# A change to a kernel

A Trainium2 kernel in Tile for eight cores. Each change is traced through the code before it is run; then its result is given, and at the end why.

## The inputs

From the reference program:

~~~python
D_MODEL = 2048
BATCH = 1
SEQ = 256
DEPTH = 1
CHUNK = 64
D_MIX = D_MODEL
D_ATTN = D_MIX // 2
D_POOL = D_MIX - D_ATTN
HEAD_DIM = 128
N_HEADS = D_ATTN // HEAD_DIM
POOL_WINDOWS = (2, 4, 8, 16)
N_POOL_GROUPS = len(POOL_WINDOWS)
POOL_GROUP_DIM = D_POOL // N_POOL_GROUPS
D_FF = ((8 * D_MODEL // 3 + 127) // 128) * 128
Q_BLOCK = 128
N_MOD = 9
D_IN_PROJ = 3 * D_ATTN + N_HEADS + D_POOL
EPS = 1e-6
kernel_name = "hybrid_fox_pool_macaron_block"
_drawn_inputs = setup_float32
def setup_float32(seed: int = 0) -> dict:
    key = jax.random.key(0)
    ks = jax.random.split(key, 20)
    L = DEPTH
    return {
        "x": _nrm(ks[0], (BATCH, SEQ, D_MODEL), 1.0),
        "c": _nrm(ks[1], (BATCH, D_MODEL), 1.0),
        "w_ada": _nrm(ks[2], (L, D_MODEL, N_MOD * D_MODEL), 0.5 * D_MODEL ** -0.5),
        "b_ada": _nrm(ks[3], (L, N_MOD * D_MODEL), 0.02),
        "ffn1_norm_g": 1.0 + _nrm(ks[4], (L, D_MODEL), 0.05),
        "ffn1_w_in": _nrm(ks[5], (L, D_MODEL, 2 * D_FF), D_MODEL ** -0.5),
        "ffn1_w_out": _nrm(ks[6], (L, D_FF, D_MODEL), D_FF ** -0.5),
        "mix_norm_g": 1.0 + _nrm(ks[7], (L, D_MODEL), 0.05),
        "w_in": _nrm(ks[8], (L, D_MODEL, D_IN_PROJ), D_MODEL ** -0.5),
        "b_forget": jax.random.uniform(ks[9], (L, N_HEADS), jnp.float32, 1.0, 4.0),
        "q_norm_g": 1.0 + _nrm(ks[10], (L, HEAD_DIM), 0.05),
        "k_norm_g": 1.0 + _nrm(ks[11], (L, HEAD_DIM), 0.05),
        "pool_w": _nrm(ks[12], (L, N_POOL_GROUPS, POOL_GROUP_DIM, POOL_GROUP_DIM), POOL_GROUP_DIM ** -0.5),
        "pool_scale": 1.0 + _nrm(ks[13], (L, D_POOL), 0.1),
        "w_out": _nrm(ks[14], (L, D_MIX, D_MODEL), D_MIX ** -0.5),
        "ffn2_norm_g": 1.0 + _nrm(ks[15], (L, D_MODEL), 0.05),
        "ffn2_w_in": _nrm(ks[16], (L, D_MODEL, 2 * D_FF), D_MODEL ** -0.5),
        "ffn2_w_out": _nrm(ks[17], (L, D_FF, D_MODEL), D_FF ** -0.5),
        "final_norm_g": 1.0 + _nrm(ks[18], (D_MODEL,), 0.05),
    }
def setup_float32(seed=0):
    import zlib
    import numpy as np
    out = dict(_drawn_inputs(seed))
    spreads = {}
    factors = {'b_ada': 2.884,
     'ffn1_norm_g': 7.48,
     'mix_norm_g': 5.109,
     'q_norm_g': 8.0,
     'k_norm_g': 8.0,
     'pool_scale': 2.864,
     'ffn2_norm_g': 7.303}
    for name, (base, spread) in spreads.items():
        noise = np.random.default_rng([zlib.crc32(name.encode()), seed]).standard_normal(out[name].shape)
        drawn = base * np.exp(spread * noise) if base else spread * noise
        out[name] = __import__('jax').numpy.asarray(drawn.astype(out[name].dtype))
    for name, factor in factors.items():
        out[name] = (out[name] * factor).astype(out[name].dtype)
    return out
def setup_inputs():
    return {k: jnp.asarray(v).astype(jnp.bfloat16) for k, v in setup_float32(0).items()}
~~~

## The kernel

This version passes the check below.

~~~python
import concourse.bass as bass
from concourse import mybir
BF = mybir.dt.bfloat16
F32 = mybir.dt.float32
I32 = mybir.dt.int32
AF = mybir.ActivationFunctionType
ALU = mybir.AluOpType
AX = mybir.AxisListType
GROUPS = [list(range(8))]
FF = 688
EPS = 1e-6
NEG = -1.0e30
KT = [(0, 115), (115, 115), (230, 115), (345, 115), (460, 114), (574, 114)]
CB = [(0, 256), (256, 256), (512, 176)]
AG_GROUPS = [[0, 1], [2], [3, 4], [5], [6, 7], [8]]
def input_shard_spec():
    a = ("core_a", "core_b", "hbm")
    return {
        "c": (None, a),
        "w_ada": (None, a, None),
        "ffn1_w_out": (None, a, None),
        "ffn2_w_out": (None, a, None),
        "b_forget": (None, a),
    }
def kernel(tc, ins, outs):
    nc = tc.nc
    out = outs[0]
    V, A, T, P = nc.vector, nc.scalar, nc.tensor, nc.gpsimd
    pid = nc.sync.partition_id()
    grp = pid // 2
    vpid = nc.vector.partition_id()
    vgrp = vpid // 2
    def mm(o, l, r, start, stop):
        return T.matmul(o, l, r, start=start, stop=stop)
    with tc.sbuf_pool(name="const", bufs=1) as cp, tc.sbuf_pool(
        name="wts", bufs=1
    ) as wp, tc.sbuf_pool(name="act", bufs=1) as ap_, tc.psum_pool(
        name="ps", bufs=1
    ) as pp:
        def bank(i, shape=(128, 512), dt=F32, name="bk"):
            return pp.tile(list(shape), dt, name=f"{name}{i}", tag=f"b{i}", bufs=1)
        gall = cp.tile([36, 9, 512], BF, name="gall")
        gath = [gall[:, g[0] : g[-1] + 1, :] for g in AG_GROUPS]
        wfall = cp.tile([128, 8, 2, 8], BF, name="wfall")
        rs = [cp.tile([128, 2048], BF, name=f"rs{h}") for h in range(2)]
        hz = [cp.tile([128, 128, 16], BF, name=f"hz{h}") for h in range(2)]
        ofull = [hz[h][:].rearrange("p t k -> p (t k)").rearrange("p (r f) -> p r f", r=8) for h in range(2)]
        shared = [gall[:], wfall[:]] + [t[:] for t in rs + hz]
        coll = tc.collective(replica_groups=GROUPS, shared_outs=shared, sems=29)
        cc = coll.__enter__()
        nsem = [0]
        def send(dst, src, acquire=None, **pat):
            sem = cc.sems[nsem[0]]
            nsem[0] += 1
            inc = cc.remote_dma_broadcast_einops(dst, src, remote_sem=sem, **pat)
            cc.wait_inc(sem, inc, acquire=[acquire if acquire is not None else dst])
        man = tc.manual_schedule()
        man.__enter__()
        wdmas = []
        small = []
        def sync_after(d, inst, why):
            tc.add_manual_dep(
                d.ins,
                inst.ins.name,
                mybir.DependencyInfo(mybir.DependencyClass.Sync, mybir.DependencyReason.DATA),
                reason=why,
            )
        def wdma(o, i, rate=330.0, hold=None):
            d = nc.sync.dma_start(out=o, in_=i)
            n = 2
            for v in o.shape:
                n *= v
            ahead, j = 0.0, len(wdmas) - 1
            while j >= 0 and ahead < 2.4:
                ahead += wdmas[j][1]
                j -= 1
            if j >= 0:
                sync_after(d, wdmas[j][0], "queue depth")
            if hold is not None:
                sync_after(d, hold, "an exchange goes first")
            wdmas.append((d, n / rate / 1e3))
            if small and (len(wdmas) <= 8 or len(wdmas) > 30):
                nc.sync.dma_start(**small.pop(0))
            return d
        xin, zns = [], []
        def load_x(h):
            t = wp.tile([128, 2048], BF, name=f"x{h}", tag="wo", bufs=6)
            zns.append(wp.tile([128, 2048], BF, name=f"zn{h}", tag="wo", bufs=6))
            for q in range(1 + h):
                n = 2048 // (1 + h)
                nc.sync.dma_start(
                    out=t[:, q * n : q * n + n],
                    in_=ins["x"][0, h * 128 : h * 128 + 128, q * n : q * n + n],
                )
            xin.append(t)
        ada_src = ins["w_ada"][0].rearrange("(k p) n -> p k n", p=128)
        ada_w = {}
        def load_ada(c, hold=None):
            t = wp.tile([128, 2, 2048], BF, name="ada", bufs=3)
            for q in range(4):
                wdma(
                    t[:, :, q * 512 : q * 512 + 512],
                    ada_src[:, :, c * 2048 + q * 512 : c * 2048 + q * 512 + 512],
                    hold=None if q else hold,
                )
            ada_w[c] = t
        def load_win(name, hold=None, at=1):
            src = ins[name][0].rearrange("(k p) (two n) -> p k two n", p=128, two=2)
            ts = []
            for k in range(16):
                t = wp.tile([128, 2, FF], BF, name="win", bufs=16)
                for a in range(2):
                    wdma(t[:, a, :], src[:, k, a, bass.ds(pid * FF, FF)], hold=hold if k == at and a == 0 else None)
                ts.append(t)
            return ts
        def load_wo(name, hold=None):
            src = ins[name][0]
            ts = []
            for i, (o, n) in enumerate(KT):
                t = wp.tile([128, 2048], BF, name="wo", bufs=6)
                for q in range(2):
                    wdma(
                        t[0:n, q * 1024 : q * 1024 + 1024],
                        src[o : o + n, q * 1024 : q * 1024 + 1024],
                        hold=None if i or q else hold,
                    )
                ts.append(t)
            return ts
        cv = cp.tile([2, 128], BF, name="cv")
        A.dma_start(out=cv[:], in_=ins["c"][0, :].rearrange("(k p) -> k p", p=128))
        load_x(0)
        wf = cp.tile([128, 2, 8], BF, name="wf")
        small.append(
            dict(
                out=wf[:],
                in_=ins["w_in"][0, bass.ds(pid * 256, 256), 3072:3080].rearrange("(k p) n -> p k n", p=128),
            )
        )
        vecs = cp.tile([51, 128], BF, name="vecs")
        for i, n in enumerate(["ffn1_norm_g", "mix_norm_g", "ffn2_norm_g"]):
            small.append(dict(out=vecs[i * 16 : i * 16 + 16, :], in_=ins[n][0, :].rearrange("(k p) -> k p", p=128)))
        bsrc = ins["b_ada"][0, :].rearrange("(c a f) -> a c f", c=9, a=4)
        small.append(dict(out=gall[32:36, :, :], in_=bsrc[:, :, :]))
        small.append(dict(out=vecs[48:49, :], in_=ins["q_norm_g"][0:1, :]))
        small.append(dict(out=vecs[49:50, :], in_=ins["k_norm_g"][0:1, :]))
        small.append(dict(out=vecs[50:51, :], in_=ins["pool_scale"][0:1, bass.ds(pid * 128, 128)]))
        load_ada(0)
        load_ada(1)
        load_x(1)
        xo = ap_.tile([128, 2048], BF, name="y", bufs=2)
        small.append(
            dict(
                out=xo[0:32, :],
                in_=ins["x"][0].rearrange("(h r) d -> h r d", h=2)[:, bass.ds(pid * 16, 16), :],
            )
        )
        bfg = cp.tile([128, 1], BF, name="bfg")
        small.append(dict(out=bfg[:], in_=ins["b_forget"][0:1, 0:1].to_broadcast([128, 1])))
        gfin = cp.tile([128, 256], BF, name="gfin")
        vi = cp.tile([128, 128], F32, name="vi")
        P.iota(vi[:], [[1, 128]], base=0, channel_multiplier=-1, allow_small_or_imprecise_dtypes=True)
        ri = cp.tile([36, 1], I32, name="ri")
        P.iota(ri[:], [[0, 1]], base=0, channel_multiplier=1)
        fi = cp.tile([128, 128], F32, name="fi")
        P.iota(fi[:], [[1, 128]], base=1, channel_multiplier=0, allow_small_or_imprecise_dtypes=True)
        vm = cp.tile([128, 128], I32, name="vm")
        P.iota(vm[:], [[1, 128]], base=128, channel_multiplier=-1)
        bi = cp.tile([128, 128], F32, name="bi")
        P.iota(bi[:], [[1, 8], [0, 16]], base=0, channel_multiplier=0, allow_small_or_imprecise_dtypes=True)
        ident = cp.tile([128, 128], BF, name="ident")
        V.tensor_scalar(ident[:], vi[:], 0.0, None, op0=ALU.is_equal)
        rif = cp.tile([36, 1], F32, name="rif")
        V.tensor_scalar(ri[:], ri[:], 3, None, op0=ALU.bitwise_and)
        V.tensor_copy(rif[:], ri[:])
        sel4 = cp.tile([36, 4], BF, name="sel4")
        V.tensor_scalar(sel4[:], fi[0:36, 0:4], -1.0, rif[:, 0:1], op0=ALU.add, op1=ALU.is_equal)
        epsb = cp.tile([128, 1], F32, name="epsb")
        V.memset(epsb[:], EPS)
        mhalf = cp.tile([128, 16], F32, name="mhalf")
        V.memset(mhalf[:], -0.5)
        def rsqrt_n(dst, src, n):
            m = ap_.tile([128, 2], F32, name="msm", bufs=2)
            w = src.shape[1]
            V.tensor_scalar(m[:, 0:w], src, n * EPS, None, op0=ALU.add)
            P.tensor_tensor(dst, m[:, 0:w], mhalf[:, 0:w], op=ALU.pow)
        zT = [None, None]
        ssx = cp.tile([128, 2, 4], F32, name="ssx")
        def prep_x(h):
            ss = ssx[:, h, :]
            zn, x = zns[h], xin[h]
            if h:
                A.activation(zn[:], x[:], AF.Square, accum_out=ss[:, 2:3])
                rsqrt_n(ss[:, 3:4], ss[:, 2:3], 2048)
                return
            A.activation(zn[:, 0:1024], x[:, 0:1024], AF.Square, accum_out=ss[:, 0:1])
            V.scalar_tensor_tensor(
                zn[:, 1024:2048], x[:, 1024:2048], 1.0, x[:, 1024:2048],
                op0=ALU.mult, op1=ALU.mult, accum_out=ss[:, 1:2],
            )
            V.tensor_add(ss[:, 2:3], ss[:, 0:1], ss[:, 1:2])
            rsqrt_n(ss[:, 3:4], ss[:, 2:3], 2048)
            scale_x(0)
        def scale_x(h):
            for g in range(2):
                c = slice(g * 1024, g * 1024 + 1024)
                V.tensor_scalar(zns[h][:, c], xin[h][:, c], ssx[:, h, 3:4], 2048.0**0.5, op0=ALU.mult, op1=ALU.mult)
        wz = cp.tile([128, 512], BF, name="wz")
        V.memset(wz[:], 0.5)
        def warm(n, b):
            pw = bank(b, name="warm")
            for _ in range(n):
                mm(pw[:], ident[:], wz[:], True, True)
        def prep_T(h, banks):
            ts = [bank(b, (128, 8, 128), BF, "zT") for b in banks]
            for k in range(16):
                T.transpose(ts[k % 2][:, k // 2, :], zns[h][:, k * 128 : k * 128 + 128], ident[:])
            zT[h] = ts
        pc = bank(5, (128, 2), BF, "pc")
        T.transpose(pc[:], cv[:], ident[0:2, 0:2])
        cact = cp.tile([128, 2], F32, name="cact")
        A.activation(cact[:], pc[:], AF.Silu)
        cb = cp.tile([128, 2, 32], BF, name="cb")
        A.activation(cb[:], cact[:].unsqueeze(2).to_broadcast([128, 2, 32]), AF.Copy)
        warm(8, 2)
        prep_x(0)
        prep_T(0, (6, 7))
        parts = {}
        chunk_of = {c: (i, j) for i, g in enumerate(AG_GROUPS) for j, c in enumerate(g)}
        def ada_mm(c, b, later=False):
            i, j = chunk_of[c]
            if j == 0:
                parts[i] = cp.tile([128, 2, 512], BF, name="part", bufs=2)
            pa = bank(b, name="pa")
            for k in range(2):
                for a in range(4):
                    last = T.matmul(
                        pa[32 * a : 32 * a + 32, :],
                        cb[:, k, :],
                        ada_w[c][:, k, a * 512 : a * 512 + 512],
                        start=k == 0,
                        stop=k == 1,
                        tile_position=(0, 32 * a),
                    )
            def finish(eng=A):
                if eng is A:
                    d = A.activation(parts[i][:, j, :], pa[:], AF.Copy)
                else:
                    d = V.tensor_copy(parts[i][:, j, :], pa[:])
                if j == len(AG_GROUPS[i]) - 1:
                    send(
                        gath[i][0:32, :, :].rearrange("p c f -> p (c f)"),
                        parts[i][0:128:32, 0 : j + 1, :].rearrange("p c f -> p (c f)"),
                        acquire=gath[i][0:32, :, :],
                        repeat="R a f -> S (R a) f",
                    )
                return d
            if later:
                return finish
            d = finish(V if c == 0 else A)
            return d if c > 1 else last
        ada_mm(0, 0)
        warm(3, 2)
        last = ada_mm(1, 1)
        send(
            wfall[:].rearrange("p r k n -> p r (k n)"),
            wf[:].rearrange("p k n -> p (k n)"),
            acquire=wfall[:],
            repeat="R p f -> S p R f",
        )
        win1 = load_win("ffn1_w_in", hold=last)
        pv = bank(5, (128, 51), BF, "pv")
        T.transpose(pv[:], vecs[:], ident[0:51, 0:51])
        gcol = cp.tile([128, 51], F32, name="gcol")
        V.tensor_copy(gcol[:], pv[:])
        prep_x(1)
        modc = cp.tile([128, 9, 16], F32, name="modc")
        def mods(i, b):
            g = AG_GROUPS[i]
            pm = bank(b, (128, 3, 16), F32, "pm")
            for j, c in enumerate(g):
                for q in range(4):
                    mm(pm[:, j, q:16:4], gath[i][:, j, q * 128 : q * 128 + 128], sel4[:], True, True)
            for j, c in enumerate(g):
                if c % 3 == 0:
                    V.tensor_copy(modc[:, c, :], pm[:, j, :])
                elif c % 3 == 1:
                    s = c // 3
                    V.scalar_tensor_tensor(
                        modc[:, c, :], pm[:, j, :], 1.0, gcol[:, s * 16 : s * 16 + 16],
                        op0=ALU.add, op1=ALU.mult,
                    )
                else:
                    V.tensor_scalar(modc[:, c, :], pm[:, j, :], 1.0 if c == 5 else 0.5, None, op0=ALU.mult)
        warm(8, 0)
        mods(0, 2)
        h1 = [hz[h][:].rearrange("p t k -> p (t k)").rearrange("p (k t) -> p k t", k=16) for h in range(2)]
        def modulate(h):
            for k in range(16):
                src = zT[h][k % 2][:, k // 2, :]
                if k % 2 == 0:
                    V.tensor_scalar(
                        h1[h][:, k, :], src, modc[:, 1, k : k + 1], modc[:, 0, k : k + 1],
                        op0=ALU.mult, op1=ALU.add,
                    )
                else:
                    A.activation(
                        h1[h][:, k, :], src, AF.Identity,
                        scale=modc[:, 1, k : k + 1], bias=modc[:, 0, k : k + 1],
                    )
        modulate(0)
        scale_x(1)
        wo1 = load_wo("ffn1_w_out")
        load_ada(2)
        x32 = cp.tile([128, 2, 16, 16], F32, name="x32")
        def own_x(b):
            px = bank(b, (128, 16, 32), BF, "px")
            for k in range(16):
                T.transpose(px[:, k, :], xo[0:32, k * 128 : k * 128 + 128], ident[0:32, 0:32])
            V.tensor_copy(x32[:], px[:].rearrange("p k (h t) -> p h t k", h=2))
        def ffn_in(pw, lhs, w, k):
            for (o, n), p in zip(CB, pw):
                mm(p[:, 0 : 2 * n], lhs(k), w[k][:, :, o : o + n], k == 0, k == 15)
        def ffn_tail(pw, lhs, w, k0=13):
            for (o, n), p in zip(CB, pw):
                for k in range(k0, 16):
                    mm(p[:, 0 : 2 * n], lhs(k), w[k][:, :, o : o + n], False, k == 15)
        def ffn_act(pw):
            a = ap_.tile([128, FF], BF, name="actv", bufs=2)
            for (o, n), p in zip(CB, pw):
                s = ap_.tile([128, 256], F32, name="silu", bufs=2)
                A.activation(s[:, 0:n], p[:, 0:n], AF.Silu)
                V.tensor_mul(a[:, o : o + n], s[:, 0:n], p[:, n : 2 * n])
            return a
        def ffn_T1(a, b):
            pt = bank(b, (128, 3, 128), BF, "pt")
            aT = ap_.tile([128, 6, 128], BF, name="actT", bufs=2)
            for i in range(3):
                o, n = KT[i]
                T.transpose(pt[0:n, i, :], a[:, o : o + n], ident[:])
            A.activation(aT[0:115, 0:3, :], pt[0:115], AF.Copy)
            return aT
        def ffn_T2(a, aT, b):
            pt = bank(b, (128, 3, 128), BF, "pt")
            for i in range(3, 6):
                o, n = KT[i]
                T.transpose(pt[0:n, i - 3, :], a[:, o : o + n], ident[:])
            V.tensor_copy(aT[0:114, 4:6, :], pt[0:114, 1:3, :])
            V.tensor_copy(aT[0:115, 3, :], pt[0:115, 0, :])
        def evac(y, j, p):
            c = slice(j * 512, j * 512 + 512)
            if j % 2:
                return V.tensor_copy(y[:, c], p)
            return A.activation(y[:, c], p, AF.Copy)
        def y_tile():
            return ap_.tile([128, 2048], BF, name="y", bufs=2)
        def rs_send(h, y, i):
            c = slice(i * 1024, i * 1024 + 1024)
            send(rs[h][:, c], y[:, c], rearrange="R (S t) f -> S (R t) f", sizes={"t": 16})
        sel16 = cp.tile([128, 16], BF, name="sel16")
        ones = cp.tile([128, 128], F32, name="ones")
        identf = cp.tile([128, 128], F32, name="identf")
        def view(bk):
            return bk[:, 0:256].rearrange("p (t k) -> p t k", k=16)
        def chain1(h, s, bk, E=V):
            t = ap_.tile([128, 16, 16], F32, name="t3", bufs=1)
            q = ap_.tile([128, 16, 16], F32, name="sq", bufs=2)
            r = ap_.tile([128, 16], F32, name="red", bufs=2)
            ps = view(bk)
            for k in range(16):
                mm(ps[:, :, k], rs[h][:, k * 128 : k * 128 + 128], sel16[:], True, True)
            V.tensor_mul(t[:], ps, modc[:, 3 * s + 2, :].unsqueeze(1).to_broadcast([128, 16, 16]))
            E.tensor_add(x32[:, h], x32[:, h], t[:])
            E.tensor_mul(q[:], x32[:, h], x32[:, h])
            def reduce():
                V.tensor_reduce(r[:], q[:], axis=AX.X, op=ALU.add)
                return r
            return reduce() if E is V else reduce
        bc = lambda c: modc[:, c, :].unsqueeze(1).to_broadcast([128, 16, 16])
        def chain2(h, s, bk, r, scaled=True, E=V):
            mm(bk[:, 256:272], ones[:], r[:], True, True)
            m = ap_.tile([128, 16], F32, name="msq", bufs=2)
            V.tensor_scalar(m[:], bk[:, 256:272], 1.0 / 2048, EPS, op0=ALU.mult, op1=ALU.add)
            rr = ap_.tile([128, 16], F32, name="rr", bufs=2)
            P.tensor_tensor(rr[:], m[:], mhalf[:], op=ALU.pow)
            xs = ap_.tile([128, 16, 16], F32, name="xs", bufs=2)
            if scaled:
                E.tensor_mul(xs[:], x32[:, h], bc(3 * s + 4))
            return rr, xs, scaled
        def chain3(h, s, rr, xs, scaled, E=V, later=False):
            hl = ap_.tile([128, 16, 16], BF, name="hl", bufs=2)
            if not scaled:
                E.tensor_mul(xs[:], x32[:, h], bc(3 * s + 1))
            E.tensor_mul(xs[:], xs[:], rr[:].unsqueeze(2).to_broadcast([128, 16, 16]))
            E.tensor_add(hl[:], xs[:], bc(3 * s))
            def go():
                send(
                    hz[h][:].rearrange("p t k -> p (t k)").rearrange("p (r f) -> p r f", r=8),
                    hl[:].rearrange("p t k -> p (t k)"),
                    acquire=hz[h][:],
                    repeat="R p f -> S p R f",
                )
            if later:
                return go
            go()
        lh1 = [lambda k, h=h: h1[h][:, k, :] for h in range(2)]
        lhh = [lambda k, h=h: hz[h][:, :, k] for h in range(2)]
        wA = [bank(i, name="w") for i in (0, 1, 2)]
        wB = None
        kb = 0
        for k in range(16):
            ffn_in(wA, lh1[0], win1, k)
            if k == 3:
                prep_T(1, (3, 4))
                modulate(1)
            if k in (7, 9, 11, 13):
                if wB is None:
                    wB = [bank(i, name="w") for i in (3, 4, 5)]
                ffn_in(wB, lh1[1], win1, kb)
                kb += 1
        wu = wp.tile([128, 16, 257], BF, name="wu")
        V.tensor_copy(
            wu[:, :, 256:257], wfall[:].rearrange("p r k n -> p (r k) n")[:, :, bass.ds(vpid, 1)]
        )
        aA = ffn_act(wA)
        V.tensor_scalar(vm[:], vm[:], 15, None, op0=ALU.bitwise_and)
        V.tensor_scalar(sel16[:], vm[:, 0:16], 0.0, None, op0=ALU.is_equal)
        V.memset(ones[:], 1.0)
        V.tensor_scalar(identf[:], vi[:], 0.0, None, op0=ALU.is_equal)
        s2 = cp.tile([128, 128], F32, name="s2")
        V.tensor_scalar(s2[:], vm[:], 0.0, None, op0=ALU.is_equal)
        def fill1(n):
            nonlocal kb
            for _ in range(n):
                if kb < 16:
                    ffn_in(wB, lh1[1], win1, kb)
                    kb += 1
        fill1(3)
        aTA = ffn_T1(aA, 7)
        fill1(1)
        ffn_T2(aA, aTA, 6)
        fill1(1)
        own_x(7)
        oA = [bank(i, name="o") for i in (0, 1, 2, 6)]
        def out_k(o, aT, w, k, js=range(4)):
            n = KT[k][1]
            for j in js:
                last = mm(o[j][:], aT[0:n, k, :], w[k][0:n, j * 512 : j * 512 + 512], k == 0, k == 5)
            return last
        for k in range(4):
            out_k(oA, aTA, wo1, k)
        load_ada(3)
        load_ada(4)
        yA = y_tile()
        for j in range(4):
            out_k(oA, aTA, wo1, 4, [j])
            out_k(oA, aTA, wo1, 5, [j])
            evac(yA, j, oA[j][:])
            if j % 2:
                rs_send(0, yA, j // 2)
        fill1(1)
        ada_mm(2, 7)
        fill1(16)
        aB = ffn_act(wB)
        ada_mm(3, 7)
        mods(1, 0)
        cA = bank(6, name="chain")
        rA = chain1(0, 0, cA)
        ada_mm(4, 1)
        aTB = ffn_T1(aB, 0)
        ffn_T2(aB, aTB, 2)
        warm(4, 3)
        rrA = chain2(0, 0, cA, rA, scaled=False)
        wqkv = wp.tile([128, 16, 3, 128], BF, name="wqkv")
        msrc = ins["w_in"][0].rearrange("(k p) n -> p k n", p=128)
        qsrc = ins["w_in"][0][:, 0:3072].rearrange("(k p) (three n) -> p k three n", p=128, three=3)
        for k in range(0, 16, 4):
            for i in range(3):
                wdma(wqkv[:, k : k + 4, i, :], qsrc[:, k : k + 4, i, bass.ds(pid * 128, 128)], 180.0)
            wdma(wu[:, k : k + 4, 0:256], msrc[:, k : k + 4, bass.ds(grp * 256 + 3080, 256)])
        load_ada(5)
        wpool = wp.tile([128, 2, 128], BF, name="wpool")
        wdma(
            wpool[:],
            ins["pool_w"][0].rearrange("g (i c) d -> c (g i) d", i=2)[
                :, bass.ds(grp * 2, 2), bass.ds((pid % 2) * 128, 128)
            ],
        )
        wmo = wp.tile([128, 2, 2048], BF, name="wmo", bufs=1)
        for i in range(2):
            for q in range(2):
                wdma(
                    wmo[:, i, q * 1024 : q * 1024 + 1024],
                    ins["w_out"][0, bass.ds(pid * 128 + i * 1024, 128), q * 1024 : q * 1024 + 1024],
                )
        def out_j(y, h, aT, w, j, b):
            o = bank(b, name="o")
            for k in range(6):
                n = KT[k][1]
                mm(o[:], aT[0:n, k, :], w[k][0:n, j * 512 : j * 512 + 512], k == 0, k == 5)
            evac(y, j, o[:])
        scr = cp.tile([128, 1], F32, name="scr")
        def exp_table():
            A.activation(scr[:], epsb[:], AF.Exp)
        yB = y_tile()
        out_j(yB, 1, aTB, wo1, 0, 3)
        mods(2, 5)
        chain3(0, 1, *rrA)
        out_j(yB, 1, aTB, wo1, 1, 4)
        rs_send(1, yB, 0)
        out_j(yB, 1, aTB, wo1, 2, 3)
        out_j(yB, 1, aTB, wo1, 3, 4)
        rs_send(1, yB, 1)
        exp_table()
        warm(3, 0)
        tri = cp.tile([128, 2, 128], BF, name="tri")
        V.tensor_scalar(tri[:, 0, :], vi[:], 0.0, None, op0=ALU.is_ge)
        V.memset(tri[:, 1, :], 1.0)
        cmask = cp.tile([128, 128], BF, name="cmask")
        V.tensor_scalar(cmask[:], vi[:], 0.0, NEG, op0=ALU.is_gt, op1=ALU.mult)
        nb = cp.tile([128, 1], F32, name="nb")
        V.tensor_copy(nb[:], bfg[:])
        gk = cp.tile([128, 1], F32, name="gk")
        V.tensor_scalar(gk[:], gcol[:, 49:50], 128.0**0.5, None, op0=ALU.mult)
        wt = cp.tile([128, 4], F32, name="wt")
        for g in range(4):
            V.memset(wt[:, g : g + 1], float(2 << g))
        wc = cp.tile([128, 3], F32, name="wc")
        V.tensor_copy(wc[:, 0:1], wt[:, bass.ds(vgrp, 1)])
        V.reciprocal(wc[:, 1:2], wc[:, 0:1])
        V.tensor_scalar(wc[:, 2:3], wc[:, 0:1], -128.0, None, op0=ALU.add)
        band = cp.tile([128, 3, 128], BF, name="band")
        bt = cp.tile([128, 2, 128], F32, name="bt")
        V.tensor_scalar(bt[:, 0, :], vi[:], wc[:, 0:1], None, op0=ALU.is_lt)
        V.scalar_tensor_tensor(bt[:, 0, :], vi[:], 0.0, bt[:, 0, :], op0=ALU.is_ge, op1=ALU.mult)
        V.scalar_tensor_tensor(band[:, 1, :], bt[:, 0, :], wc[:, 1:2], ident[:], op0=ALU.mult, op1=ALU.subtract)
        V.tensor_scalar(bt[:, 1, :], fi[:], wc[:, 0:1], None, op0=ALU.min)
        V.reciprocal(bt[:, 1, :], bt[:, 1, :])
        V.tensor_mul(bt[:, 0, :], bt[:, 0, :], bt[:, 1, :])
        V.tensor_sub(band[:, 0, :], bt[:, 0, :], ident[:])
        V.tensor_scalar(band[:, 2, :], vi[:], wc[:, 2:3], wc[:, 1:2], op0=ALU.is_lt, op1=ALU.mult)
        kT = cp.tile([128, 2, 128], BF, name="kT")
        vv = cp.tile([128, 2, 128], BF, name="vv")
        uu = cp.tile([128, 2, 256], BF, name="uu")
        nlf = cp.tile([128, 2, 2, 128], BF, name="nlf")
        def qkvu_banks(b0, b1):
            return bank(b0, name="pq"), bank(b1, (128, 257), F32, "pu")
        def qkvu(h, pq, pu, k0, k1):
            for k in range(k0, k1):
                mm(pq[:, 0:384], lhh[h](k), wqkv[:, k, :, :].rearrange("p a f -> p (a f)"), k == 0, k == 15)
                mm(pu[:], lhh[h](k), wu[:, k, :], k == 0, k == 15)
        def attn1(h, pq, pu):
            ss = ap_.tile([128, 4], F32, name="ssq", bufs=2)
            junk = ap_.tile([128, 2, 128], F32, name="junk", bufs=2)
            z = ap_.tile([128, 8], F32, name="zf", bufs=2)
            for i in range(2):
                A.activation(junk[:, i, :], pq[:, i * 128 : i * 128 + 128], AF.Square, accum_out=ss[:, i : i + 1])
            V.tensor_scalar(z[:, 0:1], pu[:, 256:257], nb[:, 0:1], -1.0, op0=ALU.add, op1=ALU.mult)
            V.scalar_tensor_tensor(z[:, 1:2], z[:, 0:1], -1.0, z[:, 0:1], op0=ALU.mult, op1=ALU.max)
            rsqrt_n(ss[:, 2:4], ss[:, 0:2], 128)
            A.activation(z[:, 2:3], z[:, 1:2], AF.Exp, scale=-1.0)
            A.activation(z[:, 2:3], z[:, 2:3], AF.Ln, bias=1.0)
            A.activation(z[:, 4:5], z[:, 0:1], AF.Exp, scale=0.0)
            qk = ap_.tile([128, 2, 128], BF, name="qk", bufs=2)
            V.tensor_scalar(qk[:, 0, :], pq[:, 0:128], ss[:, 2:3], None, op0=ALU.mult)
            V.tensor_scalar(qk[:, 1, :], pq[:, 128:256], ss[:, 3:4], None, op0=ALU.mult)
            yield
            V.scalar_tensor_tensor(z[:, 3:4], z[:, 0:1], 0.0, z[:, 2:3], op0=ALU.max, op1=ALU.add)
            V.tensor_copy(nlf[:, h, 0, :], z[:, 3:4].to_broadcast([128, 128]))
            yield qk, z
        def attn2(h, qk, z, pq, pu, b, bk):
            pt = [bank(i, (128, 128), BF, "pqt") for i in (b, bk)]
            for i in range(2):
                T.transpose(pt[i][:], qk[:, i, :], ident[:])
            qT = ap_.tile([128, 128], BF, name="qT", bufs=2)
            V.tensor_scalar(qT[:], pt[0][:], gcol[:, 48:49], None, op0=ALU.mult)
            V.tensor_scalar(kT[:, h, :], pt[1][:], gk[:, 0:1], None, op0=ALU.mult)
            A.activation(uu[:, h, :], pu[:, 0:256], AF.Copy)
            V.tensor_sub(nlf[:, h, 1, :], z[:, 3:4].to_broadcast([128, 128]), nlf[:, h, 0, :])
            V.tensor_copy(vv[:, h, :], pq[:, 256:384])
            return qT
        def attn3(h, qT, b):
            n = h + 1
            N = 128 * n
            S = bank(b, (128, 256), F32, "S")
            tr2 = tri[:].rearrange("p a b -> p (a b)")
            mm(S[:, 0:N], qT[:], kT[:, 0:n, :].rearrange("p a b -> p (a b)"), True, False)
            mm(S[:, N - 128 : N], ident[:], cmask[:], False, False)
            for lo in range(2):
                if h:
                    mm(S[:, 128:256], nlf[:, 1, lo, :], tri[:, 0, :], False, False)
                mm(S[:, 0:N], nlf[:, 0, lo, :], tr2[:, 0:N], False, lo == 1)
            st = ap_.tile([128, 4], F32, name="st", bufs=2)
            V.tensor_reduce(st[:, 0:1], S[:, 0:N], axis=AX.X, op=ALU.max, negate=True)
            pr = ap_.tile([128, 256], F32, name="pr", bufs=1)
            A.activation(pr[:, 0:N], S[:, 0:N], AF.Exp, bias=st[:, 0:1], accum_out=st[:, 1:2])
            V.reciprocal(st[:, 2:3], st[:, 1:2])
            pn = ap_.tile([128, 2, 128], BF, name="pn", bufs=2)
            V.tensor_scalar(pn[:, 0:n, :].rearrange("p a b -> p (a b)"), pr[:, 0:N], st[:, 2:3], None, op0=ALU.mult)
            return pn
        def pool1(h, mixT, b1, b2, between=lambda: None):
            pp1 = bank(b1, (128, 2, 128), F32, "pp1")
            for i in range(2):
                mm(pp1[:, i, :], uu[:, h, i * 128 : i * 128 + 128], band[:, h, :], True, h == 0)
                if h:
                    mm(pp1[:, i, :], uu[:, 0, i * 128 : i * 128 + 128], band[:, 2, :], False, True)
            pT = ap_.tile([128, 2, 128], BF, name="pT", bufs=2)
            A.activation(pT[:], pp1[:], AF.Copy)
            between()
            pp2 = bank(b2, (128, 128), F32, "pp2")
            for i in range(2):
                mm(pp2[:], wpool[:, i, :], pT[:, i, :], i == 0, i == 1)
            A.activation(mixT[:, 1, :], pp2[:], AF.Copy, scale=gcol[:, 50:51])
        def attn4(h, pn, b1):
            n = h + 1
            ppt = bank(b1, (128, 2, 128), BF, "ppt")
            for i in range(n):
                T.transpose(ppt[:, i, :], pn[:, i, :], ident[:])
            pnT = ap_.tile([128, 2, 128], BF, name="pnT", bufs=2)
            V.tensor_copy(pnT[:, 0:n, :], ppt[:, 0:n, :])
            return pnT
        def attn5(h, pnT, mixT, b2):
            n = h + 1
            po = bank(b2, (128, 128), F32, "po")
            for i in range(n):
                mm(po[:], vv[:, i, :], pnT[:, i, :], i == 0, i == n - 1)
            V.tensor_copy(mixT[:, 0, :], po[:])
        def mix_out(h, mixT, banks):
            y = y_tile()
            for j in range(4):
                o = bank(banks[j % len(banks)], name="o")
                for k in (1, 0):
                    mm(o[:], mixT[:, k, :], wmo[:, k, j * 512 : j * 512 + 512], k == 1, k == 0)
                last = evac(y, j, o[:])
                if j % 2:
                    rs_send(h, y, j // 2)
            return last
        def mix_tile():
            return ap_.tile([128, 2, 128], BF, name="mixT", bufs=2)
        xf = cp.tile([128, 2, 256], F32, name="xf")
        def rows_copy(h):
            xc = ap_.tile([128, 2, 8, 16], F32, name="xc", bufs=1)
            P.tensor_copy(xc[:], x32[:, h].rearrange("p t (b j) -> p j b t", j=2))
            return xc
        def rows_mm(h, xc, b):
            pr = bank(b, (128, 256), F32, "rows")
            for j in range(2):
                mm(pr[:, j * 128 : j * 128 + 128], xc[:, j].rearrange("p b t -> p (b t)"), identf[:], True, True)
            V.tensor_copy(xf[:, h, :], pr[:])
        pqA, puA = qkvu_banks(0, 1)
        qkvu(0, pqA, puA, 0, 16)
        load_ada(6)
        load_ada(7)
        a1 = attn1(0, pqA, puA)
        next(a1)
        cB = bank(6, name="chain")
        reduceB = chain1(1, 0, cB, P)
        qkA, zA = next(a1)
        pqB, puB = qkvu_banks(3, 2)
        warm(4, 4)
        qTA = attn2(0, qkA, zA, pqA, puA, 4, 7)
        rB = reduceB()
        pnA = attn3(0, qTA, 0)
        ada_mm(5, 5)
        rrB = chain2(1, 0, cB, rB, E=P)
        send_hB = chain3(1, 1, *rrB, E=P, later=True)
        mA = mix_tile()
        pool1(0, mA, 4, 7, lambda: warm(3, 5))
        ptA = attn4(0, pnA, 4)
        warm(1, 5)
        attn5(0, ptA, mA, 1)
        mix_out(0, mA, (0, 4, 5, 7))
        send_hB()
        mods(3, 1)
        ada_mm(6, 6)
        warm(2, 0)
        last = ada_mm(7, 5)
        win2 = load_win("ffn2_w_in", last, 0)
        warm(4, 0)
        cA = bank(6, name="chain")
        rA = chain1(0, 1, cA)
        warm(4, 0)
        qkvu(1, pqB, puB, 0, 2)
        mods(4, 7)
        rrA = chain2(0, 1, cA, rA)
        chain3(0, 2, *rrA)
        qkvu(1, pqB, puB, 2, 16)
        b1 = attn1(1, pqB, puB)
        next(b1)
        qkB, zB = next(b1)
        xcA = rows_copy(0)
        warm(4, 1)
        qTB = attn2(1, qkB, zB, pqB, puB, 5, 4)
        pnB = attn3(1, qTB, 5)
        mB = mix_tile()
        wA = [bank(i, name="w") for i in (0, 1, 2)]
        ffA = lambda *ks: [ffn_in(wA, lhh[0], win2, k) for k in ks]
        pool1(1, mB, 7, 3, lambda: ffA(0, 1))
        ptB = attn4(1, pnB, 7)
        ffA(2)
        attn5(1, ptB, mB, 4)
        last = mix_out(1, mB, (5, 7, 3, 4))
        wo2 = load_wo("ffn2_w_out", last)
        ffA(3, 4)
        rows_mm(0, xcA, 5)
        ffA(5, 6, 7)
        A.activation(scr[:], epsb[:], AF.Silu)
        ffA(8)
        cB = bank(6, name="chain")
        rB = chain1(1, 1, cB)
        load_ada(8)
        for b in range(8):
            nc.sync.dma_start(
                out=gfin[b * 16 : b * 16 + 16, :],
                in_=ins["final_norm_g"][b * 256 : b * 256 + 256].unsqueeze(0).to_broadcast([16, 256]),
            )
        ffA(9, 10, 11)
        rrB = chain2(1, 1, cB, rB)
        chain3(1, 2, *rrB)
        ffA(12)
        xcB = rows_copy(1)
        ffn_tail(wA, lhh[0], win2)
        aA = ffn_act(wA)
        warm(2, 5)
        aTA = ffn_T1(aA, 7)
        ffn_T2(aA, aTA, 6)
        kb = 0
        wB = [bank(i, name="w") for i in (3, 4, 5)]
        def fill2(n):
            nonlocal kb
            for _ in range(n):
                if kb < 13:
                    ffn_in(wB, lhh[1], win2, kb)
                    kb += 1
                elif kb == 13:
                    ffn_tail(wB, lhh[1], win2)
                    kb = 16
        def out_j(y, aT, w, j, b):
            o = bank(b, name="o")
            for k in range(6):
                n = KT[k][1]
                mm(o[:], aT[0:n, k, :], w[k][0:n, j * 512 : j * 512 + 512], k == 0, k == 5)
            c = slice(j * 512, j * 512 + 512)
            if j % 2:
                A.activation(y[:, c], o[:], AF.Copy)
            else:
                V.tensor_copy(y[:, c], o[:])
        def fin_send(h, y, i):
            send(
                rs[h][64 * i : 64 * i + 64, :].rearrange("p (r f) -> p r f", r=8),
                y[:, i * 1024 : i * 1024 + 1024],
                acquire=rs[h][64 * i : 64 * i + 64, :],
                rearrange="R (S t) (b f) -> S (b t) R f", sizes={"t": 16, "b": 4},
            )
        selg = cp.tile([36, 2, 128], BF, name="selg")
        rg = cp.tile([36, 2], F32, name="rg")
        for hf in range(2):
            V.tensor_scalar(rg[:, hf : hf + 1], rif[:], 2.0, float(hf), op0=ALU.mult, op1=ALU.add)
            V.tensor_scalar(selg[:, hf, :], bi[0:36, :], rg[:, hf : hf + 1], None, op0=ALU.is_equal)
        gate = cp.tile([128, 256], F32, name="gate")
        def gate_rows(b):
            pg = bank(b, (128, 256), F32, "pg")
            for hf in range(2):
                mm(pg[:], selg[:, hf, :], gath[5][:, 0, hf * 256 : hf * 256 + 256], hf == 0, hf == 1)
            A.activation(gate[:], pg[:], AF.Copy, scale=0.5)
        yA = y_tile()
        for j in range(4):
            out_j(yA, aTA, wo2, j, (0, 1, 2, 7)[j])
            if j % 2:
                fin_send(0, yA, j // 2)
        def fin2(h, bk):
            for r in range(8):
                mm(bk[:, 0:256], ident[:], rs[h][:, r * 256 : r * 256 + 256], r == 0, r == 7)
            t = ap_.tile([128, 256], F32, name="t3", bufs=1)
            junk = ap_.tile([128, 256], F32, name="junk", bufs=2)
            ss = ap_.tile([128, 4], F32, name="ssf", bufs=2)
            V.tensor_mul(t[:], bk[:, 0:256], gate[:])
            V.tensor_add(xf[:, h, :], xf[:, h, :], t[:])
            V.scalar_tensor_tensor(
                junk[:], xf[:, h, :], 1.0, xf[:, h, :], op0=ALU.mult, op1=ALU.mult, accum_out=ss[:, 0:1]
            )
            return ss
        def fin3(h, bk, ss):
            mm(bk[:, 256:257], s2[:], ss[:, 0:1], True, True)
            if h:
                A.activation(ss[:, 2:3], bk[:, 256:257], AF.Sqrt, scale=1.0 / 2048, bias=epsb[:, 0:1])
                V.reciprocal(ss[:, 1:2], ss[:, 2:3])
            else:
                V.tensor_scalar(ss[:, 2:3], bk[:, 256:257], 1.0 / 2048, EPS, op0=ALU.mult, op1=ALU.add)
                P.tensor_tensor(ss[:, 1:2], ss[:, 2:3], mhalf[:, 0:1], op=ALU.pow)
            o = ap_.tile([128, 256], BF, name="on", bufs=2)
            V.scalar_tensor_tensor(o[:], xf[:, h, :], ss[:, 1:2], gfin[:], op0=ALU.mult, op1=ALU.mult)
            for i in range(2):
                send(
                    ofull[h][:, 4 * i : 4 * i + 4, :],
                    o[64 * i : 64 * i + 64, :],
                    repeat="R (b t) f -> S (R t) b f", sizes={"t": 16},
                )
        def fin4(h):
            for q in range(2):
                c = slice(q * 1024, q * 1024 + 1024)
                (nc.scalar if h and q else nc.sync).dma_start(
                    out=out[0, h * 128 : h * 128 + 128, c],
                    in_=ofull[h][:, q * 4 : q * 4 + 4, :].rearrange("p b f -> p (b f)"),
                )
        fill2(3)
        ada_mm(8, 7)
        fill2(2)
        rows_mm(1, xcB, 0)
        fill2(2)
        gate_rows(1)
        bkA = bank(6, name="fin")
        ssA = fin2(0, bkA)
        fill2(4)
        fin3(0, bkA, ssA)
        fill2(16)
        fin4(0)
        aB = ffn_act(wB)
        warm(2, 1)
        aTB = ffn_T1(aB, 7)
        warm(2, 1)
        ffn_T2(aB, aTB, 6)
        A.activation(scr[:], epsb[:], AF.Sqrt)
        yB = y_tile()
        for j in range(4):
            out_j(yB, aTB, wo2, j, (3, 4)[j % 2])
            if j % 2:
                fin_send(1, yB, j // 2)
        warm(12, 1)
        bkB = bank(0, name="fin")
        ssB = fin2(1, bkB)
        fin3(1, bkB, ssB)
        fin4(1)
        man.__exit__(None, None, None)
        coll.__exit__(None, None, None)
~~~

## The check

Each version is built for the chip and then run in the instruction-level simulator with its race detector on. The run must end, and the outputs must be finite and agree with the reference within bounds. A version can fail by a data race, a semaphore race, a deadlock, NaN or inf, wrong values, a read of memory that it has not written, or a refusal by the build. The simulator fills memory that was never written with NaN and refuses most reads of bytes that still belong to an earlier tile. Tile gives a tile its slot at its first write; tiles of one tag take their slots in the order in which the code first writes them, while other ready work may be reordered; a deadlock over slots is found when the kernel is built.

## Change 1, to the kernel above

~~~diff
--- before.py
+++ after.py
@@ -356,6 +356,7 @@
         def rs_send(h, y, i):
             c = slice(i * 1024, i * 1024 + 1024)
             send(rs[h][:, c], y[:, c], rearrange="R (S t) f -> S (R t) f", sizes={"t": 16})
+        scr = cp.tile([128, 1], F32, name="scr")
         sel16 = cp.tile([128, 16], BF, name="sel16")
         ones = cp.tile([128, 128], F32, name="ones")
         identf = cp.tile([128, 128], F32, name="identf")
@@ -376,22 +377,29 @@
                 return r
             return reduce() if E is V else reduce
         bc = lambda c: modc[:, c, :].unsqueeze(1).to_broadcast([128, 16, 16])
-        def chain2(h, s, bk, r, scaled=True, E=V):
-            mm(bk[:, 256:272], ones[:], r[:], True, True)
+        def chain2(h, s, bk, r, table, E=V):
+            xs = ap_.tile([128, 16, 16], F32, name="xs", bufs=2)
+            rr = ap_.tile([128, 16], F32, name="rr", bufs=2)
             m = ap_.tile([128, 16], F32, name="msq", bufs=2)
-            V.tensor_scalar(m[:], bk[:, 256:272], 1.0 / 2048, EPS, op0=ALU.mult, op1=ALU.add)
-            rr = ap_.tile([128, 16], F32, name="rr", bufs=2)
-            P.tensor_tensor(rr[:], m[:], mhalf[:], op=ALU.pow)
-            xs = ap_.tile([128, 16, 16], F32, name="xs", bufs=2)
-            if scaled:
-                E.tensor_mul(xs[:], x32[:, h], bc(3 * s + 4))
-            return rr, xs, scaled
-        def chain3(h, s, rr, xs, scaled, E=V, later=False):
+            if table:
+                mm(bk[:, 256:272], ones[:], r[:], True, True)
+                if s is not None:
+                    E.tensor_mul(xs[:], x32[:, h], bc(3 * s + 4))
+                A.activation(m[:], bk[:, 256:272], AF.Sqrt, scale=1.0 / 2048, bias=epsb[:, 0:1])
+                V.reciprocal(rr[:], m[:])
+                return rr[:], xs
+            mm(bk[0:16, 256:257], r[:], ones[:, 0:1], True, True)
+            E.tensor_mul(xs[:], x32[:, h], bc(3 * s + 4))
+            V.tensor_scalar(m[0:16, 0:1], bk[0:16, 256:257], 1.0 / 2048, EPS, op0=ALU.mult, op1=ALU.add)
+            P.tensor_tensor(rr[0:16, 0:1], m[0:16, 0:1], mhalf[0:16, 0:1], op=ALU.pow)
+            def spread():
+                mm(bk[:, 272:288], rr[0:16, 0:1].to_broadcast([16, 128]), identf[0:16, 0:16], True, True)
+                return bk[:, 272:288], xs
+            return spread
+        def chain3(h, s, rr, xs, later=False):
             hl = ap_.tile([128, 16, 16], BF, name="hl", bufs=2)
-            if not scaled:
-                E.tensor_mul(xs[:], x32[:, h], bc(3 * s + 1))
-            E.tensor_mul(xs[:], xs[:], rr[:].unsqueeze(2).to_broadcast([128, 16, 16]))
-            E.tensor_add(hl[:], xs[:], bc(3 * s))
+            V.tensor_mul(xs[:], xs[:], rr.unsqueeze(2).to_broadcast([128, 16, 16]))
+            V.tensor_add(hl[:], xs[:], bc(3 * s))
             def go():
                 send(
                     hz[h][:].rearrange("p t k -> p (t k)").rearrange("p (r f) -> p r f", r=8),
@@ -461,6 +469,7 @@
         ada_mm(2, 7)
         fill1(16)
         aB = ffn_act(wB)
+        A.activation(scr[:], epsb[:], AF.Sqrt)
         ada_mm(3, 7)
         mods(1, 0)
         cA = bank(6, name="chain")
@@ -469,7 +478,7 @@
         aTB = ffn_T1(aB, 0)
         ffn_T2(aB, aTB, 2)
         warm(4, 3)
-        rrA = chain2(0, 0, cA, rA, scaled=False)
+        rrA = chain2(0, None, cA, rA, True)
         wqkv = wp.tile([128, 16, 3, 128], BF, name="wqkv")
         msrc = ins["w_in"][0].rearrange("(k p) n -> p k n", p=128)
         qsrc = ins["w_in"][0][:, 0:3072].rearrange("(k p) (three n) -> p k three n", p=128, three=3)
@@ -498,12 +507,12 @@
                 n = KT[k][1]
                 mm(o[:], aT[0:n, k, :], w[k][0:n, j * 512 : j * 512 + 512], k == 0, k == 5)
             evac(y, j, o[:])
-        scr = cp.tile([128, 1], F32, name="scr")
         def exp_table():
             A.activation(scr[:], epsb[:], AF.Exp)
         yB = y_tile()
         out_j(yB, 1, aTB, wo1, 0, 3)
         mods(2, 5)
+        V.tensor_mul(rrA[1][:], x32[:, 0], bc(4))
         chain3(0, 1, *rrA)
         out_j(yB, 1, aTB, wo1, 1, 4)
         rs_send(1, yB, 0)
@@ -559,14 +568,17 @@
             rsqrt_n(ss[:, 2:4], ss[:, 0:2], 128)
             A.activation(z[:, 2:3], z[:, 1:2], AF.Exp, scale=-1.0)
             A.activation(z[:, 2:3], z[:, 2:3], AF.Ln, bias=1.0)
+            A.activation(uu[:, h, :], pu[:, 0:256], AF.Copy)
             A.activation(z[:, 4:5], z[:, 0:1], AF.Exp, scale=0.0)
             qk = ap_.tile([128, 2, 128], BF, name="qk", bufs=2)
-            V.tensor_scalar(qk[:, 0, :], pq[:, 0:128], ss[:, 2:3], None, op0=ALU.mult)
-            V.tensor_scalar(qk[:, 1, :], pq[:, 128:256], ss[:, 3:4], None, op0=ALU.mult)
-            yield
+            V.tensor_mul(
+                qk[:], pq[:, 0:256].rearrange("p (a f) -> p a f", a=2),
+                ss[:, 2:4].unsqueeze(2).to_broadcast([128, 2, 128]),
+            )
             V.scalar_tensor_tensor(z[:, 3:4], z[:, 0:1], 0.0, z[:, 2:3], op0=ALU.max, op1=ALU.add)
             V.tensor_copy(nlf[:, h, 0, :], z[:, 3:4].to_broadcast([128, 128]))
-            yield qk, z
+            V.tensor_sub(nlf[:, h, 1, :], z[:, 3:4].to_broadcast([128, 128]), nlf[:, h, 0, :])
+            return qk, z
         def attn2(h, qk, z, pq, pu, b, bk):
             pt = [bank(i, (128, 128), BF, "pqt") for i in (b, bk)]
             for i in range(2):
@@ -574,11 +586,8 @@
             qT = ap_.tile([128, 128], BF, name="qT", bufs=2)
             V.tensor_scalar(qT[:], pt[0][:], gcol[:, 48:49], None, op0=ALU.mult)
             V.tensor_scalar(kT[:, h, :], pt[1][:], gk[:, 0:1], None, op0=ALU.mult)
-            A.activation(uu[:, h, :], pu[:, 0:256], AF.Copy)
-            V.tensor_sub(nlf[:, h, 1, :], z[:, 3:4].to_broadcast([128, 128]), nlf[:, h, 0, :])
-            V.tensor_copy(vv[:, h, :], pq[:, 256:384])
             return qT
-        def attn3(h, qT, b):
+        def attn3(h, qT, b, pq):
             n = h + 1
             N = 128 * n
             S = bank(b, (128, 256), F32, "S")
@@ -589,27 +598,31 @@
                 if h:
                     mm(S[:, 128:256], nlf[:, 1, lo, :], tri[:, 0, :], False, False)
                 mm(S[:, 0:N], nlf[:, 0, lo, :], tr2[:, 0:N], False, lo == 1)
+            yield
             st = ap_.tile([128, 4], F32, name="st", bufs=2)
             V.tensor_reduce(st[:, 0:1], S[:, 0:N], axis=AX.X, op=ALU.max, negate=True)
             pr = ap_.tile([128, 256], F32, name="pr", bufs=1)
             A.activation(pr[:, 0:N], S[:, 0:N], AF.Exp, bias=st[:, 0:1], accum_out=st[:, 1:2])
+            V.tensor_copy(vv[:, h, :], pq[:, 256:384])
             V.reciprocal(st[:, 2:3], st[:, 1:2])
             pn = ap_.tile([128, 2, 128], BF, name="pn", bufs=2)
             V.tensor_scalar(pn[:, 0:n, :].rearrange("p a b -> p (a b)"), pr[:, 0:N], st[:, 2:3], None, op0=ALU.mult)
-            return pn
-        def pool1(h, mixT, b1, b2, between=lambda: None):
+            yield pn
+        def pool1(h, mixT, b1, b2):
             pp1 = bank(b1, (128, 2, 128), F32, "pp1")
             for i in range(2):
                 mm(pp1[:, i, :], uu[:, h, i * 128 : i * 128 + 128], band[:, h, :], True, h == 0)
                 if h:
                     mm(pp1[:, i, :], uu[:, 0, i * 128 : i * 128 + 128], band[:, 2, :], False, True)
+            yield
             pT = ap_.tile([128, 2, 128], BF, name="pT", bufs=2)
             A.activation(pT[:], pp1[:], AF.Copy)
-            between()
+            yield
             pp2 = bank(b2, (128, 128), F32, "pp2")
             for i in range(2):
                 mm(pp2[:], wpool[:, i, :], pT[:, i, :], i == 0, i == 1)
             A.activation(mixT[:, 1, :], pp2[:], AF.Copy, scale=gcol[:, 50:51])
+            yield
         def attn4(h, pn, b1):
             n = h + 1
             ppt = bank(b1, (128, 2, 128), BF, "ppt")
@@ -624,7 +637,7 @@
             for i in range(n):
                 mm(po[:], vv[:, i, :], pnT[:, i, :], i == 0, i == n - 1)
             V.tensor_copy(mixT[:, 0, :], po[:])
-        def mix_out(h, mixT, banks):
+        def mix_out(h, mixT, banks, between=lambda: None):
             y = y_tile()
             for j in range(4):
                 o = bank(banks[j % len(banks)], name="o")
@@ -633,6 +646,8 @@
                 last = evac(y, j, o[:])
                 if j % 2:
                     rs_send(h, y, j // 2)
+                if j == 1:
+                    between()
             return last
         def mix_tile():
             return ap_.tile([128, 2, 128], BF, name="mixT", bufs=2)
@@ -650,26 +665,32 @@
         qkvu(0, pqA, puA, 0, 16)
         load_ada(6)
         load_ada(7)
-        a1 = attn1(0, pqA, puA)
-        next(a1)
-        cB = bank(6, name="chain")
-        reduceB = chain1(1, 0, cB, P)
-        qkA, zA = next(a1)
+        qkA, zA = attn1(0, pqA, puA)
         pqB, puB = qkvu_banks(3, 2)
         warm(4, 4)
         qTA = attn2(0, qkA, zA, pqA, puA, 4, 7)
+        cB = bank(6, name="chain")
+        reduceB = chain1(1, 0, cB, P)
+        mA = mix_tile()
+        sA, uA = attn3(0, qTA, 1, pqA), pool1(0, mA, 4, 7)
+        next(sA)
+        next(uA)
+        evac5 = ada_mm(5, 5, later=True)
+        pnA = next(sA)
+        next(uA)
         rB = reduceB()
-        pnA = attn3(0, qTA, 0)
-        ada_mm(5, 5)
-        rrB = chain2(1, 0, cB, rB, E=P)
-        send_hB = chain3(1, 1, *rrB, E=P, later=True)
-        mA = mix_tile()
-        pool1(0, mA, 4, 7, lambda: warm(3, 5))
+        warm(1, 0)
+        next(uA)
         ptA = attn4(0, pnA, 4)
-        warm(1, 5)
+        spreadB = chain2(1, 0, cB, rB, False, E=P)
+        evac5()
         attn5(0, ptA, mA, 1)
-        mix_out(0, mA, (0, 4, 5, 7))
-        send_hB()
+        def finB():
+            sends.append(chain3(1, 1, *spreadB(), later=True))
+        sends = []
+        mix_out(0, mA, (0, 4, 5, 7), finB)
+        A.activation(scr[:], epsb[:], AF.Sqrt)
+        sends[0]()
         mods(3, 1)
         ada_mm(6, 6)
         warm(2, 0)
@@ -679,22 +700,27 @@
         cA = bank(6, name="chain")
         rA = chain1(0, 1, cA)
         warm(4, 0)
-        qkvu(1, pqB, puB, 0, 2)
+        qkvu(1, pqB, puB, 0, 1)
         mods(4, 7)
-        rrA = chain2(0, 1, cA, rA)
+        qkvu(1, pqB, puB, 1, 4)
+        rrA = chain2(0, 1, cA, rA, True)
+        exp_table()
         chain3(0, 2, *rrA)
-        qkvu(1, pqB, puB, 2, 16)
-        b1 = attn1(1, pqB, puB)
-        next(b1)
-        qkB, zB = next(b1)
+        qkvu(1, pqB, puB, 4, 16)
+        qkB, zB = attn1(1, pqB, puB)
         xcA = rows_copy(0)
         warm(4, 1)
         qTB = attn2(1, qkB, zB, pqB, puB, 5, 4)
-        pnB = attn3(1, qTB, 5)
         mB = mix_tile()
+        sB, uB = attn3(1, qTB, 5, pqB), pool1(1, mB, 7, 3)
+        next(sB)
+        next(uB)
+        pnB = next(sB)
+        next(uB)
         wA = [bank(i, name="w") for i in (0, 1, 2)]
         ffA = lambda *ks: [ffn_in(wA, lhh[0], win2, k) for k in ks]
-        pool1(1, mB, 7, 3, lambda: ffA(0, 1))
+        ffA(0, 1)
+        next(uB)
         ptB = attn4(1, pnB, 7)
         ffA(2)
         attn5(1, ptB, mB, 4)
@@ -714,9 +740,9 @@
                 in_=ins["final_norm_g"][b * 256 : b * 256 + 256].unsqueeze(0).to_broadcast([16, 256]),
             )
         ffA(9, 10, 11)
-        rrB = chain2(1, 1, cB, rB)
-        chain3(1, 2, *rrB)
+        spreadB = chain2(1, 1, cB, rB, False)
         ffA(12)
+        chain3(1, 2, *spreadB())
         xcB = rows_copy(1)
         ffn_tail(wA, lhh[0], win2)
         aA = ffn_act(wA)
~~~

### Trace

1. Hunks in order.
- `scr` moves earlier in `cp`, same size.
- `chain2` gains `table` and two paths: Sqrt plus `V.reciprocal`, or a [16,1] column in bank 6 columns 256 and 272:288 with a deferred `spread`. `chain3` loses `scaled` and `E`.
- A Sqrt is written to `scr`; the first `chain2` call has `s=None`; `V.tensor_mul(rrA[1][:], ...bc(4))` supplies the scaling.
- `attn1` becomes a plain function, takes over the `uu` copy and second `nlf` part, and fuses the `qk` scaling.
- `attn2` drops its `uu`, `nlf` and `vv` lines. `attn3` and `pool1` become generators; `attn3` copies `vv` from `pq`.
- `mix_out` gains `between`. The half-0 block is reordered: S in bank 1, `ada_mm(5, 5, later=True)`, `finB`.
- The half-1 block splits `qkvu` as 0–1, 1–4, 4–16 and uses the generators. The last `chain2(1, 1, ...)` uses `spread`.

2. `chain2(0, None, cA, rA, True)`: is anything read unwritten? `mm(bk[:, 256:272], ones[:], r[:])` fills 16 columns on 128 partitions; `A.activation(m[:], ..., AF.Sqrt, bias=epsb[:, 0:1])` fills all of `m`, and the reciprocal all of `rr`. `xs` stays empty until `V.tensor_mul(rrA[1][:], x32[:, 0], bc(4))`. That line follows `mods(2, 5)`, whose group is [3, 4], so `modc` 3 and 4 exist. `chain3(0, 1)` then adds `bc(3)`. The old unscaled form also multiplied by `bc(3*1+1)` = `bc(4)`, so the product is unchanged. `scr` and `epsb` exist before the Sqrt.

3. The column path, arithmetic: `mm(bk[0:16, 256:257], r[:], ones[:, 0:1])` has K=128, M=16, N=1, giving the sum over partitions for each of 16 tokens, on partitions 0–15. `m[0:16, 0:1]` and `rr[0:16, 0:1]` touch the same 16 partitions; GpSimd sees only SBUF. `spread` has stationary `rr` broadcast to [16,128] and moving `identf[0:16, 0:16]`: out[p, j] = sum over k of rr[k]·I[k, j] = rr[j] on all 128 partitions. That is the [128,16] value wanted. `identf` and `ones` are written long before.

4. Is a step-0 stationary operand legal? Partitions come from dim 0 with 16 rows; the free dim has step 0, count 128, an ordinary element step. Both operands are fp32. The Trainium skill states for fast weight load that fp32 is outside it, and gives a column-step range containing 0 in any case. No stated rule refuses it, though the printed lines hold no other such matmul, so some doubt stays.

5. `V.tensor_mul(xs[:], xs[:], rr.unsqueeze(2)...)` with `rr = bk[:, 272:288]`: the Trainium skill's PSUM page allows VectorE one PSUM tensor input. `xs` is SBUF, so exactly one is PSUM. In the table path `rr[:]` is an SBUF access pattern. Both have `unsqueeze`.

6. Do the `start=True` matmuls in bank 6 damage live data? The PSUM page says `first_mm` clears bits, not data. `chain1`'s 16 matmuls per view are each complete groups, and no group is open when columns 256 or 272:288 are written. Harmless.

7. Indices: `chain2(1, 0, ..., False, E=P)` uses `bc(4)`, followed by `chain3(1, 1)` with `bc(3)`. `chain2(0, 1, ..., True)` uses `bc(7)` after `mods(4, 7)` (chunks 6, 7), then `bc(6)`. `chain2(1, 1)` likewise. These agree with the earlier code.

8. `attn1`: `pq[:, 0:256]` viewed [128,2,128] times `ss[:, 2:4]` broadcast to the same shape; one PSUM input, and `ss[:, 2:4]` comes from `rsqrt_n`. No `yield` is left in its body, so `qkA, zA = attn1(...)` unpacks a pair. `z[:, 3:4]` is written before both `nlf` lines.

9. Generators: `attn3` has two yields, and `next(sA)` is called twice, the second returning `pn`. `pool1` has three yields and three `next(uA)`; the last yield prevents StopIteration. The same counts hold for `sB` and `uB`: two, and three (before `ffA`, before `ffA(0, 1)`, after it).

10. Bank order, half 0. Could a new tile be first written while an older one on its bank still has a later access?
- Bank 0: `pqA` now lives to the `vv` copy in the second `next(sA)`. S is in bank 1, and the next bank 0 tile is `warm(1, 0)`, after that copy.
- Bank 1: `puA` is last read by the `uu` copy and `z` in `attn1`; S comes later. `po` from `attn5(0, ptA, mA, 1)` follows the exp and the max that read S.
- Bank 4: `warm(4, 4)`, `pt[0]` (read into `qT`), `pp1` (read into `pT`), `ppt`, then `mix_out`. Sequential.
- Bank 7: `pt[1]` (read into `kT`), `pp2`, then `mix_out` j=3.
- Bank 5: `pa` of chunk 5 is held until `evac5()`. Between the two the PE writes banks 0, 7, 4 and 6 only; the removed `warm(3, 5)` would have conflicted. `mix_out` j=2 uses bank 5 after `evac5()`.
- Bank 6: `cB` is held from `chain1(1, 0)` to `finB`, which runs at j=1. The next tile is `ada_mm(6, 6)`, after `mix_out`; then `cA`.

11. Bank order, half 1. `pqB` in bank 3 is last read by the `vv` copy in the second `next(sB)`; `pp2` in bank 3 comes with the third `next(uB)`, later. `puB` in bank 2 ends with `attn1`; `wA` in bank 2 starts at `ffA(0, 1)`. S in bank 5 follows `pt[0]`, read into `qTB`. `pp1` in bank 7 follows the `mods(4, 7)` reads. `cB` in bank 6 ends at `chain3(1, 2, *spreadB())`; `ffn_T2(aA, aTA, 6)` comes after.

12. Queue cycles: PE waits on `rs[1]` in `chain1(1, 0)` before S. Its senders, `rs_send(1, yB, ...)`, stand earlier on every core, so no core waits on a step behind that wait. V reduces S, then `pn`, then `reduceB`; GpSimd's `q` does not wait on those. `spread` waits on GpSimd's pow, which waits on V's `m`, issued before `mix_out`. No ring.

13. SBUF tags: `xs`, `rr`, `msq`, two slots each. `xs` for half 0 is first written after `mods(2, 5)` and ends in `chain3(0, 1)`; half 1 follows in `chain2(1, 0)`. Use order matches first-write order throughout. `parts[3]` is first written in `evac5()`, before `parts[4]`.

14. Sends: 6 gathers, 1 `wf`, 8 reduce sends, 4 `hz`, 4 `fin_send`, 4 in `fin3` make 27, within `sems=29`. The order remains chunk 5, two for half 0, then `sends[0]()`. Is `hz[1]` safe from a remote overwrite? A core reaches `chain3(1, 1)` only after `rs[1]` arrived from all, and each sender had by then used `h1[1]` in `fill1`. For `rs[0]`, `mix_out(0)` needs `hz[0]` from all, sent after their `chain1(0, 0)`. Both orders survive. `sends = []` is bound before `finB` is called.

15. `vv[:, h, :]` moved: its reader is `attn5`, after the copy in both halves. `uu` moved earlier; its reader `pool1` follows. `qkvu(1)` still covers k 0 to 15 once each, start at 0 and stop at 15, with its banks untouched between pieces.

16. Weighing: no fault was found. The riskiest new access is the `vv` read of `pqA` kept alive in bank 0, closed by `sA, uA = attn3(0, qTA, 1, pqA), ...` moving S to bank 1. The remaining doubt is the step-0 fp32 stationary operand, which would be a build refusal. The forecast is a pass.

Verdict before the run: it passes the check (chance of passing: 85 in 100).

### Result

The version passed the check.

## Why change 1 passed

A near version deadlocked:

~~~text
concourse.bass_interp.DeadlockException: Deadlock detected!
Tile S0_925 (needed by I-926, InstMatmult from kernel.py::34) is waiting for a slot of tag 'b0' of pool 'ps' (bufs=1); all of that tag's slots are held by pq0_824.
If the tiles on a line above must be live at the same time, raise bufs= for their tag or give some of them another tag.
Core 0, ins I-927, InstMatmult from kernel.py::34 deadlocked waiting for instruction I-926, InstMatmult from kernel.py::34 to start in instruction I-927
Core 0, ins I-928, InstMatmult from kernel.py::34 deadlocked waiting for instruction I-927, InstMatmult from kernel.py::34 to start in instruction I-928
[cut]
~~~

From that version to this one:

~~~diff
--- before.py
+++ after.py
@@ -673,5 +673,5 @@
         reduceB = chain1(1, 0, cB, P)
         mA = mix_tile()
-        sA, uA = attn3(0, qTA, 0, pqA), pool1(0, mA, 4, 7)
+        sA, uA = attn3(0, qTA, 1, pqA), pool1(0, mA, 4, 7)
         next(sA)
         next(uA)
@@ -680,5 +680,5 @@
         next(uA)
         rB = reduceB()
-        warm(1, 5)
+        warm(1, 0)
         next(uA)
         ptA = attn4(0, pnA, 4)
~~~

The easiest place to break is bank 0. The change moves `V.tensor_copy(vv[:, h, :], pq[:, 256:384])` out of `attn2` into the second part of `attn3`, after the max and exp that read S. So `pqA` holds tag `b0` at least until `VectorE` has reduced S; the exp runs on `ScalarE`, and the copy does not wait for it.

The near version wrote `attn3(0, qTA, 0, pqA)`. Its message says that S waits for a slot of `b0` held by `pq0_824`. That slot is freed only by the `vv` copy, which `VectorE` issues after the reduce of S, and the reduce needs S: a cycle. The rule is in the message: with `bufs=1`, a new tile waits until the holder's accesses are over.

`sA, uA = attn3(0, qTA, 1, pqA), ...` puts S in bank 1 instead, where `puA` was last read inside `attn1` (`z` and the moved `uu` copy).

The second hunk bears on the same rule. `warm(1, 5)` would meet chunk 5's `pa`, held until `evac5()`. That evacuation is issued on `ScalarE` behind the copy of `pp2`, whose matmul follows the warm-up on the PE. It is a likely second cycle, not run alone. `warm(1, 0)` comes after the `vv` copy, so bank 0 can be released.

The trace in hindsight. The forecast was right. Step 10 decided it: it kept `pqA` in bank 0 up to the `vv` copy, put S in bank 1, held chunk 5's bank 5 until `evac5()`, and noted that a `warm` there would conflict. The near version's message confirms the first hazard; the second was not run alone.

Recounted: two yields in `attn3`, three in `pool1`, and 6 + 1 + 8 + 4 + 4 + 4 = 27 sends against 29 semaphores.

The pass settles, for this check, the doubt of steps 4 and 16 about the step-0 fp32 stationary operand. Step 4 inferred legality from fast weight load's range and the lack of a refusing rule; it left that open. The pass shows nothing about that operand on a chip.

To carry over. When a change moves the last read of a one-slot PSUM tile to a later point, list every tile of that bank first written before the new read, and check whether that read is queued behind work that needs the new tile. Do the same for a tile whose evacuation is deferred by a `later=True` call.
